# A change to a kernel

A Trainium2 kernel in Tile. Each change is traced through the code before it is run; then its result is given, and at the end why.

## The inputs

From the reference program:

~~~python
D_MODEL = 2048
BATCH = 1
SEQ = 256
DEPTH = 1
N_MEM = 256
D_MIX = D_MODEL
GROUP_W = D_MIX // 4
GLA_HEADS = 4
GLA_DV = GROUP_W // GLA_HEADS
GLA_DK = GLA_DV // 2
GLA_QK = GLA_HEADS * GLA_DK
GLA_V = GLA_HEADS * GLA_DV
GLA_RANK = 16
GLA_GATE_NORM = 16.0
GLA_CHUNK = 64
FNET_GROUPS = 4
FNET_CH = GROUP_W // FNET_GROUPS
HY_W = GROUP_W
HY_ORDER = 2
HY_BANDS = 16
HY_EMB = 2 * HY_BANDS + 1
HY_FFN = 64
HY_DECAY_SLOW = -math.log(1e-2) / 1.5
HY_DECAY_FAST = -math.log(1e-2) / 0.3
SC_W = GROUP_W
SHORT_W = 3
IN_SPLITS = (GLA_QK, GLA_QK, GLA_V, GLA_V, 2 * GLA_RANK, GROUP_W, 3 * HY_W, 3 * SC_W)
D_IN = 2 * GLA_QK + 2 * GLA_V + 2 * GLA_RANK + GROUP_W + 3 * HY_W + 3 * SC_W
XA_HEADS = 4
XA_HD = D_MODEL // XA_HEADS
D_FF = ((8 * D_MODEL // 3 + 255) // 256) * 256
EPS = 1e-6
DEPTH_2 = 2
CHUNK = 64
Q_BLOCK = 128
N_A = DEPTH_2 // 2
N_B = DEPTH_2 - N_A
CONV_E = D_MODEL
CONV_WIDTH = 31
DIFF_HEADS = 8
DIFF_HEAD_DIM = 128
DIFF_V = DIFF_HEADS * 2 * DIFF_HEAD_DIM
def setup_inputs(seed=0):
    out = dict(first_inputs(seed))
    for name, value in second_inputs(seed + 1).items():
        if name != "x":
            out[name + "_2"] = value
    return out
def setup_inputs(seed=0):
    import zlib
    import numpy as np
    out = dict(_drawn_inputs(seed))
    spreads = {}
    factors = {'gla_gk_b': 4.565,
     'gla_norm_g': 8.0,
     'hy_ffn_b1': 8.0,
     'hy_ffn_b2': 7.66,
     'hy_sin_freq': 8.0,
     'grp_norm_g': 3.203,
     'mem_norm_g': 8.0,
     'a_norm_g_2': 4.831,
     'a_dw_b_2': 2.892,
     'a_ln_g_2': 6.014,
     'a_ln_b_2': 6.394,
     'kv_norm_g_2': 5.857,
     'k_norm_g_2': 8.0,
     'b_norm_g_2': 6.071,
     'b_q_norm_g_2': 8.0,
     'b_subln_g_2': 8.0}
    for name, (base, spread) in spreads.items():
        noise = np.random.default_rng([zlib.crc32(name.encode()), seed]).standard_normal(out[name].shape)
        drawn = base * np.exp(spread * noise) if base else spread * noise
        out[name] = __import__('jax').numpy.asarray(drawn.astype(out[name].dtype))
    for name, factor in factors.items():
        out[name] = (out[name] * factor).astype(out[name].dtype)
    return out
~~~

## The kernel

This version passes the check below. Parts that the changes do not touch are left out, as marked.

~~~python
import math
from contextlib import ExitStack
import numpy as np
import concourse.bass as bass
import concourse.tile as tile
from concourse import mybir
from concourse._compat import with_exitstack
F32 = mybir.dt.float32
R32 = mybir.dt.float32r
I32 = mybir.dt.int32
AF = mybir.ActivationFunctionType
ALU = mybir.AluOpType
AX = mybir.AxisListType
P = 128
D = 2048
S = 256
DFF = 5632
EPS = 1e-6
TAPS = 31
NARROW = 2
LAM_INIT = 0.8 - 0.6 * math.exp(-0.3 * (2 - 1))
NEG = -3.0e38
IN_CHUNKS = (("hv", 2080), ("hx1", 2592), ("hx2", 3104), ("qk", 0), ("v", 512), ("g", 1024),
             ("f", 1568), ("sc", 4128), ("sh", 4640), ("sb", 3616))
LR0 = 1536
VEC = (("n0", 16), ("n1", 16), ("n2", 16), ("mem", 16), ("fin", 16), ("an", 16), ("kvn", 16), ("bn", 16),
       ("dwb", 16), ("lng", 16), ("lnb", 16), ("glag", 1), ("grp", 12), ("hyw", 36), ("scw", 12),
       ("kng", 1), ("qng", 1), ("subg", 2), ("hb1", 1), ("hb2", 1), ("hfr", 1), ("dww", TAPS * 16))
VOFF = {}
_o = 0
for _n, _c in VEC:
    VOFF[_n] = _o
    _o += _c
NVEC = _o
@with_exitstack
def two_block_kernel(ctx: ExitStack, tc: tile.TileContext, io: dict, dbg=None, stop=None):
    nc = tc.nc
    PS = bass.MemoryType.PSUM
    cpool = ctx.enter_context(tc.tile_pool(name="cpool", bufs=1))
    gpool = ctx.enter_context(tc.tile_pool(name="gpool", bufs=30))
    wpool = ctx.enter_context(tc.tile_pool(name="wpool", bufs=6))
    spool = ctx.enter_context(tc.tile_pool(name="spool", bufs=2))
    accp = ctx.enter_context(tc.tile_pool(name="accp", bufs=4, space=PS))
    auxp = ctx.enter_context(tc.tile_pool(name="auxp", bufs=4, space=PS))
    count = [0]
    def g(shape, dt=F32, name="g"):
        count[0] += 1
        return gpool.tile([P] + shape, dt, tag="g", name=f"{name}_{count[0]}")
    def small(shape, name, bufs=6):
        count[0] += 1
        return spool.tile([P] + shape, F32, tag=name, name=f"{name}_{count[0]}", bufs=bufs)
    def const(shape, name, dt=F32):
        return cpool.tile(shape, dt, tag=name, name=name)
    def act(out, in_, func=AF.Copy, **kw):
        nc.scalar.activation(out=out, in_=in_, func=func, **kw)
    def tt(out, a, b, op, eng=None):
        (eng or nc.vector).tensor_tensor(out=out, in0=a, in1=b, op=op)
    def stt(out, a, s, b, op0, op1):
        nc.vector.scalar_tensor_tensor(out=out, in0=a, scalar=s, in1=b, op0=op0, op1=op1)
    def ts(out, a, s1, op0, s2=None, op1=None):
        if op1 is None:
            nc.vector.tensor_scalar(out=out, in0=a, scalar1=s1, scalar2=None, op0=op0)
        else:
            nc.vector.tensor_scalar(out=out, in0=a, scalar1=s1, scalar2=s2, op0=op0, op1=op1)
    def mm(out, lhsT, rhs, start=True, stop=True):
        nc.tensor.matmul(out, lhsT=lhsT, rhs=rhs, start=start, stop=stop)
    def mm3(out, a, b, start=True, stop=True):
        mm(out, a[0], b[0], start, False)
        mm(out, a[0], b[1], False, False)
        mm(out, a[1], b[0], False, stop)
    def at_(pair, *idx):
        return tuple(x[idx] for x in pair)
    def tr(out, in_, n=P):
        nc.tensor.transpose(out, in_, ident[:n, :n])
    def rsqrt(out, t, name, pause=1):
        u = small(list(t.shape[1:]), "ru" + name)
        if pause:
            yield pause
        act(u, t, AF.Sqrt)
        if pause:
            yield pause
        nc.vector.reciprocal(out=out, in_=u)
        stt(u, out, -0.5, out, ALU.mult, ALU.mult)
        tt(u, u, t, ALU.mult)
        stt(out, u, 1.5, out, ALU.add, ALU.mult)
    def rstd(out, ss, n, name, pause=1):
        t = small(list(ss.shape[1:]), "rt" + name)
        ts(t, ss, 1.0 / n, ALU.mult, EPS, ALU.add)
        yield from rsqrt(out, t, name, pause)
    def sumsq(out, x):
        j = small([512], "junk", 1)
        act(j[:, : x.shape[-1]], x, AF.Square, accum_out=out)
    ident = const([P, P], "ident")
    vec = const([P, NVEC], "vec")
    negt = const([P, 2], "negt")
    ind = const([P, 2], "ind")
    hyw1 = const([33, 64], "hyw1")
    hyw2 = const([64, 64], "hyw2")
    ones = const([P, 1], "ones")
    neglam = const([P, 1], "neglam")
    ga = const([P, 16], "ga")
    r = {k: const([P, 2], "r_" + k) for k in ("x", "mem", "q", "qk", "f", "b")}
    r34 = const([P, 2, 2], "r_34")
    r["h3"], r["h34"] = r34[:, 0, :], r34[:, 1, :]
    def V(name, i=0, n=P):
        o = VOFF[name] + i
        return vec[:n, o : o + 1]
    tasks = []
    banks = [4]
    done = set()
    def spawn(gen, beside=False):
        tasks.append([gen, 0, beside])
    def take(n):
        while banks[0] < n:
            yield
        banks[0] -= n
        count[0] += 1
        return [auxp.tile([P, 512], F32, tag="aux", name=f"aux{count[0]}_{i}") for i in range(n)]
    def give(n):
        banks[0] += n
    def until(*names):
        while not all(n in done for n in names):
            yield
    def step():
        turns = 2 if "mixers" not in done else 3
        for t in list(tasks):
            if t[1] > 0:
                t[1] -= 1
                continue
            if t[2] and not turns:
                continue
            try:
                w = next(t[0])
                t[1] = (w or 1) - 1
                if w and t[2]:
                    turns -= 1
            except StopIteration:
                tasks.remove(t)
    LH = {}
    def transpose_chunk(ps, x):
        for b in range(2):
            pv = ps[b].rearrange("p (q t) -> p q t", q=2)
            for q in range(2):
                for t in range(2):
                    tr(pv[:, q, t * P : (t + 1) * P], x[:, t, (2 * b + q) * P : (2 * b + q + 1) * P])
    def split_from(name, j, srcs, gains=None):
        hi = g([4, S], R32, "hi")
        lo = g([4, S], R32, "lo")
        if gains is None:
            for b in range(2):
                h = hi[:, 2 * b : 2 * b + 2, :]
                act(h, srcs[b])
                tt(lo[:, 2 * b : 2 * b + 2, :], srcs[b], h.bitcast(F32), ALU.subtract)
        else:
            for k in range(4):
                src = srcs[k // 2][:, k % 2, :]
                act(hi[:, k, :], src, scale=gains[k])
                stt(lo[:, k, :], src, gains[k], hi[:, k, :].bitcast(F32), ALU.mult, ALU.subtract)
        LH[name, j] = (hi, lo)
    def parts_of(src, shape, name, gain=None, n=P):
        pair = g(shape, R32, name + "h"), g(shape, R32, name + "l")
        put_parts(pair, src, gain, n)
        return pair
    def put_parts(pair, src, gain=None, n=P):
        hi, lo = pair[0][:n], pair[1][:n]
        if gain is None:
            act(hi, src)
            tt(lo, src, hi.bitcast(F32), ALU.subtract)
        else:
            act(hi, src, scale=gain)
            stt(lo, src, gain, hi.bitcast(F32), ALU.mult, ALU.subtract)
    def halves(ps):
        return [p.rearrange("p (q t) -> p q t", q=2) for p in ps]
    def to_lhs(x, *targets):
        ps = yield from take(2)
        transpose_chunk(ps, x)
        for name, j, gains in targets:
            split_from(name, j, halves(ps), gains)
        give(2)
    units = []
    def chunk(lhs, w, kunits, done_cb, n=512):
        box = {}
        res = []
        for i, (j, u) in enumerate(kunits):
            res.append(dict(lhs=(lhs, j), w=w, u=u, box=box, first=i == 0, last=i == len(kunits) - 1,
                            cb=done_cb, n=n))
        return res
    def narrow(lhs, w, us, done_cb):
        box = {}
        return [dict(lhs=(lhs, 2 * i), w=w, u=u, box=box, first=i == 0, last=i == 1, cb=done_cb, n=256)
                for i, u in enumerate(us)]
    def pair_order(a, b):
        return a[:-1] + b[:-1] + a[-1:] + b[-1:]
    RAW, AHEAD = 3, 2
    WARM, ROWS0 = 14, 2
    CONV_STEP, LAG1, LAG2 = 13, 2, 2
    split_at = [0]
    dma_at = [0]
    raws = {}
    parts = {}
    def emit_dma(i):
        u = units[i]
        if i == 0:
            t = wpool.tile([P, 4, 512], F32, tag="raw", name="raw0", bufs=RAW)
            for h in range(2):
                nc.sync.dma_start(out=t[:, 2 * h : 2 * h + 2, :], in_=io[u["w"]][u["u"]][:, 2 * h : 2 * h + 2, :])
            raws[i] = t
            return
        if u["w"] == "lr":
            return
        t = wpool.tile([P, 4, 512], F32, tag="raw", name=f"raw{i}", bufs=RAW)
        nc.sync.dma_start(out=t, in_=io[u["w"]][u["u"]])
        raws[i] = t
    def emit_split(h):
        i, hf = divmod(h, 2)
        u = units[i]
        if dma_at[0] <= i:
            emit_dma(i)
            dma_at[0] = i + 1
        if u["w"] == "lr":
            if hf == 0:
                lrw = g([16, 32], name="lrw")
                nc.gpsimd.dma_start(out=lrw, in_=io["lrw"])
                ab = g([16, 2, 32], R32, name="lrs")
                act(ab[:, :, 0, :], lrw)
                tt(ab[:, :, 1, :], lrw, ab[:, :, 0, :].bitcast(F32), ALU.subtract)
                parts[i, 0] = ab
            return
        src = raws[i][:, 2 * hf : 2 * hf + 2, :]
        a = wpool.tile([P, 2, 512], R32, tag="wh", name=f"wh{h}")
        b = wpool.tile([P, 2, 512], R32, tag="wl", name=f"wl{h}")
        act(a, src)
        tt(b, src, a.bitcast(F32), ALU.subtract, u.get("eng"))
        parts[i, hf] = (a, b)
        if hf == 1:
            del raws[i]
    def ahead(h):
        h = min(h, 2 * len(units))
        while split_at[0] < h:
            emit_split(split_at[0])
            split_at[0] += 1
            i = split_at[0] // 2
            while dma_at[0] < min(i + RAW, len(units)):
                emit_dma(dma_at[0])
                dma_at[0] += 1
    def emit_mm(i, hf):
        u = units[i]
        box = u["box"]
        if u["first"] and hf == 0:
            box["ps"] = [accp.tile([P, 512], F32, tag="acc", name=f"acc{i}_{t}") for t in range(2)]
        ps = box["ps"]
        if u["w"] == "lr":
            if hf:
                return
            w = parts.pop((i, 0)).rearrange("p k a n -> p k (a n)")
            for k in range(16):
                for e, x in enumerate(LH["x", k // 4]):
                    mm(ps[0][:64, :S], w[:, k, :], x[:, k % 4, :], k + e == 0, k + e == 16)
            return
        wh, wl = parts.pop((i, hf))
        if u["n"] == 256:
            wh, wl = (w.rearrange("p k (a n) -> p (k a) n", a=2) for w in (wh, wl))
            ks = [(u["lhs"][1] + hf, q, q) for q in range(4)]
        else:
            ks = [(u["lhs"][1], 2 * hf + q, q) for q in range(2)]
        n = u["n"]
        for e, (j, k, q) in enumerate(ks):
            hi, lo = LH[u["lhs"][0], j]
            f = u["first"] and hf == 0 and e == 0
            l = u["last"] and hf == 1 and e == len(ks) - 1
            for t in range(2):
                o = ps[t][:, :n]
                a, b = hi[:, k, t * P : (t + 1) * P], lo[:, k, t * P : (t + 1) * P]
                mm(o, a, wh[:, q, :], f, False)
                mm(o, a, wl[:, q, :], False, False)
                mm(o, b, wh[:, q, :], False, l)
    def late(u):
        yield from until("r x")
        u["cb"](u["box"]["ps"])
    def run():
        for i, u in enumerate(units):
            l, j = u["lhs"]
            keys = [(l, j)] if u["n"] == 512 else [(l, j), (l, j + 1)] if u["n"] == 256 else [(l, k) for k in range(4)]
            n = 0
            while not all(k in LH for k in keys):
                step()
                n += 1
                assert n < 200, (keys, u["w"], i, [t[0].__name__ for t in tasks])
            for hf in range(2):
                emit_mm(i, hf)
                ahead(int(2 * i + hf + 1 + 2 * AHEAD))
            if u["last"]:
                if "r x" in done:
                    u["cb"](u["box"]["ps"])
                else:
                    spawn(late(u))
            step()
        n = 0
        while tasks:
            step()
            n += 1
            if stop is not None and n > 60:
                break
            assert n < 500, [t[0].__name__ for t in tasks]
    def scaled(ps, rr, func=AF.Copy, name="ev", n=512):
        o = g([2, n], name=name)
        for t in range(2):
            act(o[:, t, :], ps[t][:, :n], func, scale=rr[:, t : t + 1])
        return o
    X = {}
    MIX = {}
    def load_chunk(src, c, name):
        o = g([2, 512], name=name)
        nc.gpsimd.dma_start(out=o, in_=io[src].rearrange("(t p) d -> p t d", p=P)[:, :, c * 512 : (c + 1) * 512])
        return o
    class Rows:
        def __init__(self, key, eng):
            self.key, self.eng, self.acc = key, eng, None
        def add(self, raw):
            act(raw, raw, AF.Square)
            if self.acc is None:
                self.acc = raw
            else:
                tt(self.acc, self.acc, raw, ALU.add, self.eng)
        def finish(self):
            acc, key = self.acc, self.key
            for n in (2, 1):
                tt(acc[:, 0:n, :], acc[:, 0:n, :], acc[:, n : 2 * n, :], ALU.add, self.eng)
            yield 1
            (ps,) = yield from take(1)
            for t in range(2):
                mm(ps[:, t : t + 1], acc[:, 0, t * P : (t + 1) * P], ones)
            ss = small([2], "ss" + key, 1)
            nc.vector.tensor_copy(ss, ps[:, 0:2])
            give(1)
            yield from rstd(r[key], ss, D, key, 0 if key == "x" else 1)
            if key == "x":
                ts(r["qk"], r["x"], 0.125, ALU.mult)
                done.add("r x")
    def finish_stats(ss, out, n, key):
        s2 = small([2, 2], "s2" + key, 1)
        tt(s2, ss[:, 0:2, :], ss[:, 2:4, :], ALU.add)
        s1 = small([2], "s1" + key, 1)
        tt(s1, s2[:, 0, :], s2[:, 1, :], ALU.add)
        yield from rstd(out, s1, n, key)
    def load_rows(src, j, q=None):
        raw = g([4, S], name="raw" + src)
        (q or nc.gpsimd).dma_start(out=raw, in_=io[src][:, 4 * j : 4 * j + 4, :])
        return raw
    def operand(raw, name, gains, j):
        rv = raw.rearrange("p (a q) t -> p a q t", a=2)
        split_from(name, j, [rv[:, 0], rv[:, 1]], gains)
    def mem_operands():
        yield from until("in sc")
        rows = Rows("mem", nc.gpsimd)
        raws = [load_rows("memT", j) for j in range(2)]
        yield from until("in sh")
        for j in range(4):
            raw = raws.pop(0)
            operand(raw, "mem", [V("mem", 4 * j + k) for k in range(4)], j)
            rows.add(raw)
            if j < 2:
                raws.append(load_rows("memT", j + 2))
            yield 1
        yield from rows.finish()
    def mix_done(y, grp, gains):
        ss = small([2], "ssg%d" % grp, 1)
        for t in range(2):
            sumsq(ss[:, t : t + 1], y[:, t, :])
        yield 1
        rr = small([2], "rg%d" % grp, 1)
        yield from rstd(rr, ss, 512, "g%d" % grp)
        for t in range(2):
            act(y[:, t, :], y[:, t, :], scale=rr[:, t : t + 1])
        yield 1
        yield from to_lhs(y, ("mix", grp, gains))
    def short_conv(x, wname, wbase):
        ps = yield from take(2)
        transpose_chunk(ps, x)
        hv = halves(ps)
        y = g([4, S], name="scy")
        for k in range(4):
            w = [V(wname, (wbase + k) * 3 + j) for j in range(3)]
            src = hv[k // 2][:, k % 2, :]
            act(y[:, k, :], src, scale=w[1])
            stt(y[:, k, 1:S], src[:, 0 : S - 1], w[0], y[:, k, 1:S], ALU.mult, ALU.add)
            stt(y[:, k, 0 : S - 1], src[:, 1:S], w[2], y[:, k, 0 : S - 1], ALU.mult, ALU.add)
        give(2)
        yield 2
        ps = yield from take(2)
        for t in range(2):
            for k in range(4):
                tr(ps[t][:, k * P : (k + 1) * P], y[:, k, t * P : (t + 1) * P])
        return ps
    def hyena_short(i):
        n = ("hv", "hx1", "hx2")[i]
        yield 1
        ps = yield from short_conv(MIX.pop(n), "hyw", 4 * i)
        o = g([2, 512], name=n + "c")
        for t in range(2):
            act(o[:, t, :], ps[t])
        give(2)
        MIX[n + "c"] = o
        done.add(n + "c")
    def reduce_sin(out, x, n):
        k = g([S], name="sk")
        magic = 12582912.0
        ts(k[:n], x, 1.0 / (2 * math.pi), ALU.mult, magic, ALU.add)
        ts(k[:n], k[:n], magic, ALU.subtract)
        c1 = 6.28125
        c2 = float(np.float32(2 * math.pi - c1).view(np.uint32) & np.uint32(0xFFFFF000))
        c2 = float(np.array([int(c2)], np.uint32).view(np.float32)[0])
        c3 = 2 * math.pi - c1 - c2
        for c in (c1, c2, c3):
            stt(x, k[:n], -c, x, ALU.mult, ALU.add)
        lim = 3.1415925
        ts(x, x, lim, ALU.min, -lim, ALU.max)
        act(out, x, AF.Sin)
    def hyena_filter():
        def loaded(shape, name, src, n=P):
            raw = g(shape, name=name)
            nc.sync.dma_start(out=raw[:n], in_=src)
            yield 2
            return parts_of(raw[:n], shape, name, n=n)
        featT = g([S], name="featT")
        nc.sync.dma_start(out=featT[:33], in_=io["featT"])
        w3 = []
        for o in range(2):
            w3.append((yield from loaded([2, 512], "hyw3", io["hyw3"][:, o], 64)))
        hprev = None
        for layer in range(2):
            (ps,) = yield from take(1)
            if layer == 0:
                mm(ps[:64, :S], hyw1, featT[:33])
            else:
                mm(ps[:64, :S], hyw2, hprev[:64])
            x = g([S], name="sx")
            ts(x[:64], ps[:64, :S], V("hb1" if layer == 0 else "hb2", 0, 64), ALU.add, V("hfr", 0, 64), ALU.mult)
            give(1)
            h = g([S], name="sh")
            reduce_sin(h[:64], x[:64], 64)
            hprev = h
            yield 1
        hp = parts_of(hprev[:64], [S], "shp", n=64)
        fqs = g([2, 512], name="fq")
        fz = yield from loaded([2, 512], "fz", io["fz"])
        MIX["fz"] = fz
        for o in range(2):
            dec = g([2, 512], name="dec")
            nc.sync.dma_start(out=dec, in_=io["decay"][o : o + 1, :].partition_broadcast(P))
            sk = small([512], "skip", 1)
            nc.sync.dma_start(out=sk[0:1], in_=io["skip"][o : o + 1, :])
            yield 2
            act(dec, dec, AF.Abs)
            hh = [g([2, 512], name="hh%d" % d) for d in range(2)]
            for d in range(2):
                ps = yield from take(2)
                for t in range(2):
                    mm3(ps[t], at_(hp, slice(0, 64), slice(t * P, (t + 1) * P)), at_(w3[o], slice(0, 64), d))
                for t in range(2):
                    act(hh[d][:, t, :], dec[:, d, :], AF.Exp, scale=negt[:, t : t + 1])
                    tt(hh[d][:, t, :], ps[t], hh[d][:, t, :], ALU.mult)
                give(2)
                yield 1
            nc.vector.memset(hh[1][0:1, 0, :], 0.0)
            a = g([2, 512], name="fa")
            tt(a, hh[0], hh[1], ALU.add)
            tt(a[0:1, 0, :], a[0:1, 0, :], sk[0:1], ALU.add)
            tt(hh[1], hh[0], hh[1], ALU.subtract)
            ap = parts_of(a, [2, 512], "fa")
            yield 1
            dp = parts_of(hh[1], [2, 512], "fd")
            yield 1
            fre = g([2, 512], name="fre")
            fp = g([2, 512], name="fp")
            fq = fqs[:, o, :]
            def freq(ps, c0, x):
                for k in range(2):
                    mm3(ps, at_(fz, slice(None), k, slice(c0, c0 + P)), at_(x, slice(None), k), k == 0, k == 1)
            for b in range(2):
                ps = yield from take(2)
                freq(ps[0], b * P, ap)
                freq(ps[1], 256 + b * P, dp)
                act(fre[:, b, :], ps[0])
                act(fp[:, b, :], ps[1])
                if b == 0:
                    act(fq, ps[0])
                    nc.vector.memset(fp[0:1, 0, :], 0.0)
                give(2)
                yield 1
            (ps,) = yield from take(1)
            freq(ps, 256, ap)
            act(fq[0:1, :], ps[0:1, :])
            give(1)
            MIX["filt", o] = (fre, fp, fq)
            done.add("filt%d" % o)
            yield 1
            if o == 0:
                MIX["iz"] = yield from loaded([4, S], "iz", io["iz"])
                done.add("iz")
    def long_conv(z, o):
        fre, fp, fq = MIX.pop(("filt", o))
        fz = MIX["fz"]
        zp = parts_of(z, [2, 512], "z")
        yield from until("iz")
        iz = MIX["iz"]
        out = yield from take(2)
        yield 1
        for b in range(2):
            ps = yield from take(2)
            for q in range(2):
                for k in range(2):
                    mm3(ps[q], at_(fz, slice(None), k, slice(q * 256 + b * P, q * 256 + (b + 1) * P)),
                        at_(zp, slice(None), k), k == 0, k == 1)
            yr = g([2, 512], name="yraw")
            tmp = g([2, 512], name="ytmp")
            tt(yr[:, 0, :], ps[0], fre[:, b, :], ALU.mult)
            tt(yr[:, 1, :], ps[0], fp[:, b, :], ALU.mult)
            tt(tmp[:, 0, :], ps[1], fp[:, b, :], ALU.mult)
            tt(tmp[:, 1, :], ps[1], fq if b == 0 else fre[:, b, :], ALU.mult)
            give(2)
            tt(yr[:, 0, :], yr[:, 0, :], tmp[:, 0, :], ALU.subtract)
            tt(yr[:, 1, :], yr[:, 1, :], tmp[:, 1, :], ALU.add)
            yield 1
            yp = parts_of(yr, [2, 512], "yp")
            yield 1
            for t in range(2):
                for q in range(2):
                    mm3(out[t], at_(iz, slice(None), 2 * q + b, slice(t * P, (t + 1) * P)), at_(yp, slice(None), q),
                        b + q == 0, b + q == 2)
        return out
    def hyena():
        yield from until("hvc", "hx1c", "filt0")
        ps = yield from long_conv(MIX.pop("hvc"), 0)
        x1 = MIX.pop("hx1c")
        for t in range(2):
            tt(x1[:, t, :], ps[t], x1[:, t, :], ALU.mult)
        give(2)
        yield from until("hx2c", "filt1")
        ps = yield from long_conv(x1, 1)
        x2 = MIX.pop("hx2c")
        for t in range(2):
            tt(x2[:, t, :], ps[t], x2[:, t, :], ALU.mult)
        give(2)
        MIX.pop("fz")
        MIX.pop("iz")
        done.add("hyena")
        yield from mix_done(x2, 2, [V("grp", 4 + k) for k in range(4)])
    def gla():
        yield from until("gla in", "hyena")
        gl = g([8, P], name="gl")
        nc.sync.dma_start(out=gl, in_=io["gl"])
        gkw = g([2, 512], name="gkw")
        nc.sync.dma_start(out=gkw[:64, 0, :], in_=io["gkw"])
        nc.sync.dma_start(out=gkw[:, 1, :], in_=io["gkb"].partition_broadcast(P))
        yield 2
        glm, gmask = gl[:, 0:6], gl[:, 6:8]
        glr = g([6, P], R32, "glr")
        act(glr, glm)
        indr = small([2], "indr", 1).bitcast(R32)
        act(indr, ind)
        qk, v, sg, lr = (MIX.pop(k) for k in ("qk", "v", "g", "lr"))
        ps = yield from take(2)
        gk = g([2, 512], name="gk")
# ... lines 565 to 595 left out
        def times(kind, src, t):
            ev = e[kind][:, t, :].rearrange("p (h d k) -> p h d k", h=4, d=2)
            tt(ev, ev, src[:, t].unsqueeze(2).to_broadcast([P, 4, 2, 64]), ALU.mult)
        for t in range(2):
            gv = [x[:, t, :].rearrange("p (h d k) -> p h d k", h=4, d=2) for x in gp]
            for m in range(3):
# ... lines 602 to 611 left out
                elif m == 1:
                    act(e["eb"][:, t, :], ps, AF.Exp)
                    times("eb", q4, t)
                else:
                    act(e["el"][:, t, :], ps, AF.Exp)
                    times("el", k4, t)
# ... lines 618 to 620 left out
        def S_(n):
            return st[n // 2][:, n % 2, :]
# ... lines 623 to 723 left out
    def shortconv():
        p = MIX.pop("sp")
        yield 1
        ps = yield from short_conv(p, "scw", 0)
        y = g([2, 512], name="yd")
        for t in range(2):
            act(y[:, t, :], ps[t])
        give(2)
        yield from until("in sb")
        tt(y, y, MIX.pop("sb"), ALU.mult)
        yield 1
        yield from mix_done(y, 3, [V("grp", 8 + k) for k in range(4)])
    def in_done(name):
        def cb(ps):
            rx = r["x"]
            if name == "g":
                MIX[name] = scaled(ps, rx, AF.Silu, name)
                done.add("gla in")
            elif name == "qk":
                o = g([2, 512], name="qk")
# ... lines 744 to 751 left out
            elif name == "sh":
# ... lines 753 to 756 left out
                spawn(shortconv(), True)
            else:
                MIX[name] = scaled(ps, rx, name=name)
            if name in ("hv", "hx1", "hx2"):
                spawn(hyena_short(("hv", "hx1", "hx2").index(name)), True)
            if name == "f":
                spawn(fnet(), True)
            done.add("in " + name)
        return cb
    for c, (name, _) in enumerate(IN_CHUNKS):
        units += chunk("x", "w_in", [(j, 4 * c + j) for j in range(4)], in_done(name))
        if name == "qk":
            units += [dict(lhs=("x", 0), w="lr", u=0, box={}, first=True, last=True, cb=in_done("lr"), n=32)]
    KT, VM = {}, {}
    def key_done(h):
        def task(k):
            yield 1
            ps = yield from take(2)
            transpose_chunk(ps, k)
            o = g([4, S], name="KT")
            for b in range(2):
                act(o[:, 2 * b : 2 * b + 2, :], halves(ps)[b])
            give(2)
            KT[h] = o
        def cb(ps):
            spawn(task(scaled(ps, r["mem"], name="k")))
        return cb
    def val_done(h):
        def cb(ps):
            VM[h] = scaled(ps, r["mem"], name="VM")
        return cb
    for c in range(8):
        units += chunk("mem", "w_xkv", [(j, 4 * c + j) for j in range(4)], key_done(c) if c < 4 else val_done(c - 4))
    SSX = {}
    def residual(key, nxt, j):
        def task():
            yield 1
            for t in range(2):
                sumsq(SSX[key][:, j, t : t + 1], X[j][:, t, :])
            yield from to_lhs(X[j], *nxt(j))
            if j == 3:
                yield from finish_stats(SSX[key], r[key], D, key)
                if key == "q":
                    done.add("mixers")
                    ts(r["qk"], r["q"], 512 ** -0.5, ALU.mult)
        def cb(ps):
            if j == 0:
                SSX[key] = small([4, 2], "ss" + key, 1)
            for t in range(2):
                tt(X[j][:, t, :], X[j][:, t, :], ps[t], ALU.add)
            spawn(task())
        return cb
    def load_x():
        for c in range(4):
            X[c] = load_chunk("x", c, "X")
            yield 1
    def out_first(ps):
        pass
    MIXORD = (2, 1, 3, 0)
# ... lines 816 to 862 left out
    def q_done(h):
        def cb(ps):
            spawn(head(h, scaled(ps, r["qk"], name="q")))
        return cb
# ... lines 867 to 871 left out
    GU = {}
    def gate_done(j):
        def cb(ps):
            GU[j] = scaled(ps, r["f"], AF.Silu, "gate")
        return cb
    def up_done(j):
        def task():
            yield 1
            yield from to_lhs(GU.pop(j), ("act", j, None))
        def cb(ps):
            for t in range(2):
                stt(GU[j][:, t, :], ps[t], r["f"][:, t : t + 1], GU[j][:, t, :], ALU.mult, ALU.mult)
            spawn(task())
        return cb
    def gate_up(j):
        return (chunk("ff", "w_gate_up", [(k, 4 * j + k) for k in range(4)], gate_done(j))
                + chunk("ff", "w_gate_up", [(k, 4 * (11 + j) + k) for k in range(4)], up_done(j)))
    def add_only(c):
        def cb(ps):
            for t in range(2):
                tt(X[c][:, t, :], X[c][:, t, :], ps[t], ALU.add)
        return cb
# ... lines 894 to 919 left out
        def cb(ps):
            if c == 0:
                SSX["h3"] = small([4, 2], "ssh3", 1)
                SSX["h34"] = small([4, 2], "ssh34", 1)
            for t in range(2):
                tt(X[c][:, t, :], X[c][:, t, :], ps[t], ALU.add)
            spawn(task())
# ... lines 927 to 935 left out
    CV, ZT = {}, {}
    bst = small([2, 8, 6], "bst", 1)
    def a_done(c, n=512):
        def cb(ps):
            CV["a", c] = scaled(ps, r["h34"], name="a", n=n)
        return cb
    YQ = []
    conv_busy = [0]
    def conv_load(y, c0):
        (ps,) = yield from take(1)
        pv = ps.rearrange("p (q t) -> p q t", q=2)
        for q in range(2):
            for t in range(2):
                tr(pv[:, q, t * P : (t + 1) * P], y[:, t, c0 + q * P : c0 + (q + 1) * P])
        return pv
    def conv_feed():
        for i in range(8):
            while ("y", i) not in CV:
                yield
            if i < 2 * NARROW or i % 2 == 0:
                yield LAG1
            while len(YQ) > 1:
                yield 1
            y, c0 = CV.pop(("y", i))
            pv = yield from conv_load(y, c0)
            YQ.append((i // 2, i % 2, pv))
    def conv():
        left = CONV_STEP
        for n in range(8):
            while not YQ:
                yield 1
                left = CONV_STEP
# ... lines 968 to 973 left out
            for s in range(1, TAPS):
                for q in range(2):
                    if not left:
                        yield 1
                        left = CONV_STEP
# ... lines 979 to 985 left out
    def conv_back(c, half, acc):
        yield LAG2 if c + half < 4 else 1
        (ps,) = yield from take(1)
        if half == 0:
# ... lines 990 to 998 left out
        give(1)
        done.add("conv%d" % (2 * c + half))
    def b_done(c, n=512):
        def cb(ps):
            s = scaled(ps, r["h34"], AF.Sigmoid, "sig", n)
            a = CV.pop(("a", c))
            tt(a, a, s, ALU.mult)
            for i in range(n // 256):
                CV["y", c + i] = (a, 256 * i)
        return cb
    def z_done(c):
        def task(z):
            yield 1
            ps = yield from take(2)
            transpose_chunk(ps, z)
            o = g([4, S], name="zT")
            for b in range(2):
                act(o[:, 2 * b : 2 * b + 2, :], halves(ps)[b])
            give(2)
            ZT[c] = o
        def cb(ps):
            spawn(task(scaled(ps, r["h34"], AF.Silu, "z")))
        return cb
    def layer_norm():
        yield from until(*["conv%d" % c for c in range(8)])
        mv = small([2, 2], "mv", 1)
        for t in range(2):
# ... lines 1026 to 1033 left out
        for c in range(5):
            if c < 4:
# ... lines 1036 to 1040 left out
                give(2)
                while c not in ZT:
                    yield 1
                tt(o, o, ZT.pop(c), ALU.mult)
            if prev is not None:
                ov = prev.rearrange("p (a q) t -> p a q t", a=2)
                split_from("ao", c - 1, [ov[:, 0], ov[:, 1]])
# ... lines 1048 to 1059 left out
    def kvb(j):
        return [("kv", j, [V("kvn", 4 * j + k) for k in range(4)]), ("b", j, [V("bn", 4 * j + k) for k in range(4)])]
    for c in range(4):
        units += chunk("ao", "a_w_out", [(j, 4 * c + j) for j in range(4)], residual("b", kvb, c))
    KB, VB, QB, OB = {}, {}, {}, {}
    def lam():
        bl = g([2, 2, P], name="bl")
        nc.gpsimd.dma_start(out=bl, in_=io["lam"].partition_broadcast(P))
        yield 1
        tt(bl[:, :, 0, :], bl[:, :, 0, :], bl[:, :, 1, :], ALU.mult)
        s = small([2], "lams", 1)
        nc.vector.tensor_reduce(out=s, in_=bl[:, :, 0, :], axis=AX.X, op=ALU.add)
        act(s, s, AF.Exp)
        tt(neglam, s[:, 1:2], s[:, 0:1], ALU.subtract)
        ts(neglam, neglam, LAM_INIT, ALU.subtract)
    def qk_done(c, into, gain, scale):
        def task(x):
# ... lines 1077 to 1089 left out
            if into is QB:
                o = g([4, S], R32, "qTh"), g([4, S], R32, "qTl")
                for b in range(2):
                    put_parts(at_(o, slice(None), slice(2 * b, 2 * b + 2)), halves(ps)[b], gain)
            else:
                o = g([4, S], name="kT")
                for b in range(2):
# ... lines 1097 to 1101 left out
        def cb(ps):
            spawn(task(scaled(ps, r["b"], name="qk")), True)
        return cb
    def vb_done(c):
        def cb(ps):
            VB[c] = scaled(ps, r["b"], name="VB")
        return cb
    def diff_pair(c):
        q, k = QB.pop(c), parts_of(KB.pop(c), [4, S], "kp")
        o = g([2, 512], name="ob")
        left = [2]
        yield 1
        v = []
        spawn(diff_head(c, 0, q, k, v, o, left), True)
        yield 2
        spawn(diff_head(c, 1, q, k, v, o, left), True)
        v += parts_of(VB.pop(c), [2, 512], "vp")
    def diff_head(c, hh, q, k, v, o, left):
# ... lines 1120 to 1166 left out
        left[0] -= 1
        if not left[0]:
            OB[c] = o
    def zb_done(c):
        def task(z):
            while c not in OB:
                yield 1
            o = OB.pop(c)
            tt(o, o, z, ALU.mult)
            yield 1
            yield from to_lhs(o, ("bo", c, [V("subg", k % 2) for k in range(4)]))
        def cb(ps):
            spawn(task(scaled(ps, r["b"], AF.Silu, "zb")))
        return cb
# ... lines 1181 to 1188 left out
    def last_done(c):
        def cb(ps):
            ov = io["out"].rearrange("(t p) d -> p t d", p=P)
            for t in range(2):
                tt(X[c][:, t, :], X[c][:, t, :], ps[t], ALU.add)
                nc.sync.dma_start(out=ov[:, t, c * 512 : (c + 1) * 512], in_=X[c][:, t, :])
        return cb
    bo = [chunk("bo", "b_w_out", [(j, 4 * c + j) for j in range(4)], last_done(c)) for c in range(4)]
    units += pair_order(bo[0], bo[1]) + bo[2] + bo[3]
    def at(n, gen, beside=False):
        def later():
            yield n
            yield from gen
        spawn(later(), beside)
    if stop is not None:
        del units[stop:]
    with tc.manual_schedule():
# ... lines 1206 to 1210 left out
        wps = auxp.tile([P, 512], F32, tag="aux", name="warm")
# ... lines 1212 to 1224 left out
        def starts():
            nc.sync.dma_start(out=vec[:, n0 + 16 :], in_=io["vec"][:, n0 + 16 :])
            for t, n in ((ident, "ident"), (negt, "negt"), (ind, "ind"), (hyw1, "hyw1"), (hyw2, "hyw2")):
                nc.sync.dma_start(out=t, in_=io[n])
            rows = Rows("x", nc.vector)
            yield ROWS0
            for j in range(4):
                rows.add(xr[j])
                if j == 1:
                    yield 1
            yield from rows.finish()
            tt(ga, vec[:, VOFF["fin"] : VOFF["fin"] + 16], vec[:, VOFF["an"] : VOFF["an"] + 16], ALU.mult)
# ... lines 1237 to 1246 left out
        run()
        if dbg is not None:
            dbg(locals())
def _units(w, cols=None):
    k, n = w.shape
    return np.ascontiguousarray(
        w.reshape(k // 512, 4, P, n // 512, 512).transpose(3, 0, 2, 1, 4)).reshape(-1, P, 4, 512)
def _col(v):
    return v.reshape(-1, P).T
# ... lines 1256 to 1291 left out
def _arrays(inp):
    a = {k: np.asarray(v) for k, v in inp.items()}
    o = {}
    x, mem = a["x"][0], a["mem"][0]
    o["x"], o["mem"] = x, mem
    for n, v in (("xT", x), ("memT", mem)):
        o[n] = np.ascontiguousarray(v.T.reshape(16, P, S).transpose(1, 0, 2))
    w = a["w_in"][0]
# ... lines 1300 to 1310 left out
    def put(name, v):
        vec[: v.shape[0], VOFF[name] : VOFF[name] + v.shape[1]] = v
    ng = a["norm_g"][0]
    for i in range(3):
        put("n%d" % i, _col(ng[i]))
    for n, k in (("mem", "mem_norm_g"), ("fin", "final_norm_g"), ("an", "a_norm_g_2"), ("kvn", "kv_norm_g_2"),
                 ("bn", "b_norm_g_2"), ("dwb", "a_dw_b_2"), ("lng", "a_ln_g_2"), ("lnb", "a_ln_b_2"),
                 ("glag", "gla_norm_g"), ("grp", "grp_norm_g"), ("kng", "k_norm_g_2"), ("qng", "b_q_norm_g_2"),
# ... lines 1319 to 1341 left out
def kernel(**inputs):
    import concourse.bacc as _bacc
    from concourse.bass_utils import run_bass_kernel_spmd as _run
    arrays = _arrays(inputs)
    nc = _bacc.Bacc("TRN2", target_bir_lowering=False, num_devices=1)
    io = {n: nc.dram_tensor(f"in_{n}_dram", v.shape, mybir.dt.from_np(v.dtype), kind="ExternalInput").ap()
          for n, v in arrays.items()}
    io["out"] = nc.dram_tensor("out_0_dram", (S, D), F32, kind="ExternalOutput").ap()
    with tile.TileContext(nc) as tc:
        two_block_kernel(tc, io)
    r = _run(nc, [{f"in_{n}_dram": v for n, v in arrays.items()}], core_ids=[0])
    return r.results[0]["out_0_dram"].reshape(1, S, D)
~~~

## The check

Each version is built for the chip and then run in the instruction-level simulator with its race detector on. The run must end, and the outputs must be finite and agree with the reference within bounds. A version can fail by a data race, a semaphore race, a deadlock, NaN or inf, wrong values, a read of memory that it has not written, or a refusal by the build. The simulator fills memory that was never written with NaN and refuses most reads of bytes that still belong to an earlier tile. Tile gives a tile its slot at its first write; tiles of one tag take their slots in the order in which the code first writes them, while other ready work may be reordered; a deadlock over slots is found when the kernel is built. The race detector takes semaphore waits and drains, with what follows from them, as order. Queue order serves between TensorE's matmuls and transposes, except in the row-tile case below; on another engine it does not order a compute instruction's write after an earlier compute instruction's read, whatever the distance. It also counts as data races, when nothing orders them, two engines on one PSUM bank and 32-partition quadrant, reads included; two matmuls from different row tiles of one tiling mode into one bank and quadrant; and two Pool instructions in which different Q7 cores both read or both write the same 16 partitions, the cores being counted from each operand's start partition. A wait on an engine's compute instruction covers its earlier compute instructions. Most reads of SBUF or PSUM bytes last written under another tensor's name are refused, padding included.

## Change 1, to the kernel above

~~~diff
--- before.py
+++ after.py
@@ -192,6 +192,7 @@
     def pair_order(a, b):
         return a[:-1] + b[:-1] + a[-1:] + b[-1:]
     RAW, AHEAD = 3, 2
+    MEMY = (2, 2)
     WARM, ROWS0 = 14, 2
     CONV_STEP, LAG1, LAG2 = 13, 2, 2
     split_at = [0]
@@ -326,7 +327,7 @@
             acc, key = self.acc, self.key
             for n in (2, 1):
                 tt(acc[:, 0:n, :], acc[:, 0:n, :], acc[:, n : 2 * n, :], ALU.add, self.eng)
-            yield 1
+            yield 1 if key == "x" else MEMY[1]
             (ps,) = yield from take(1)
             for t in range(2):
                 mm(ps[:, t : t + 1], acc[:, 0, t * P : (t + 1) * P], ones)
@@ -361,7 +362,7 @@
             rows.add(raw)
             if j < 2:
                 raws.append(load_rows("memT", j + 2))
-            yield 1
+            yield MEMY[0]
         yield from rows.finish()
     def mix_done(y, grp, gains):
         ss = small([2], "ssg%d" % grp, 1)
~~~

### Trace

1. The diff, hunk by hunk.
 - Hunk 1 adds the Python tuple `MEMY = (2, 2)`, a step-count constant that touches no buffer.
 - Hunk 2, in `Rows.finish`, changes `yield 1` to `yield 1 if key == "x" else MEMY[1]`. It moves the later emission of the column-sum matmuls (one aux bank), `ss` and `r[key]`.
 - Hunk 3, in `mem_operands`, changes `yield 1` to `yield MEMY[0]`. It moves the emission of each `operand(...)` after the first (g tiles hi and lo) and of its `rows.add`.

2. Meaning of a yield. `step()` runs `w = next(t[0])` and then `t[1] = (w or 1) - 1`. A yield of 1 leaves 0, so the task resumes in the next step. A yield of 2 leaves 1, so one step is spent on `t[1] -= 1` and the task resumes two steps later. The conditional parses as `yield (1 if key == "x" else 2)`, so the "x" row statistics keep their pace.

3. Fixed points on the unit side. `run()` emits the two halves of a unit, calls `u["cb"]` if the unit is last, then calls `step()` once. The order in `IN_CHUNKS` ends "sc", "sh", "sb", each with four units. Then come the `"mem"` chunks from `for c in range(8)`, the first with `key_done(0)`. Let step 0 be the step after the last "sh" unit, whose callback does `done.add("in " + name)`. The "sb" units then own steps 1 to 4, and mem chunk 0 owns steps 5, 6, 7 and 8. The callback of chunk 0 runs just before step 8.

4. Does a mem unit find its operand? The wait is `while not all(k in LH for k in keys)`. After the change `operand` for j = 0, 1, 2, 3 is emitted at steps 0, 2, 4 and 6. The units with j = 0 to 3 are emitted before steps 5, 6, 7 and 8. Each key is present by then: j = 3 is set at step 6 and needed after step 7. So the wait inserts no extra `step()` calls, and the count of step 3 stands.

5. The raw tiles. `raws` begins with loads 0 and 1; loads 2 and 3 are appended at trips j = 0 and j = 1, and `pop(0)` takes them in order. Trip j = 3 pops load 3 and leaves the list empty. `rows.add` squares in place after `operand` has read the raw tile, as before. Nothing changes here except duration. Whether the longer hold strains the 30 slots of tag "g" cannot be totalled from the printed lines.

6. When is `r["mem"]` first written? Before the change: trips at steps 0, 1, 2 and 3; `finish` starts at step 4 with the two adds; after `yield 1`, step 5 does `take(1)`, the two matmuls, the copy to `ss`, and `rstd` up to the first pause of `rsqrt`. Step 6 emits the Sqrt and step 7 emits `nc.vector.reciprocal(out=out, in_=u)` into `r["mem"]`. The callback precedes step 8, so the write came first by a single step, provided no bank wait or turn limit held it.

7. After the change: trips at steps 0, 2, 4 and 6; the `yield` of trip 3 resumes at step 8, where `finish` emits the adds. `MEMY[1]` = 2 resumes at step 10: `take(1)`, matmuls, `ss`. Sqrt follows at step 11, and the reciprocal into `r["mem"]` at step 12. Any wait in `take`, or a turn limit if the task was spawned beside, only makes that later.

8. Who reads `r["mem"]`, and when? `key_done(0)`'s `cb` is `spawn(task(scaled(ps, r["mem"], name="k")))`. The argument `scaled(...)` is evaluated at once, in the callback: `act(o[:, t, :], ps[t][:, :n], func, scale=rr[:, t : t + 1])`. Is there a guard? `late` waits only for "r x", done long before, and the callback takes no `until` on the mem statistics. So the read is emitted before step 8 and the first write at step 12.

9. Could tracking repair the order? Tile derives dependencies from emission order, so the early read gains no edge from a later write; the write instead becomes a successor of the read. `r["mem"]` is `const([P, 2], "r_mem")`, and no other printed line writes it. Lines 1206 to 1246 are partly left out and are not guessed at. The second chunk's callback comes before step 12 as well, so `key_done(1)` also reads early.

10. Weighing. The x statistics, the operand keys and the raw list hold. The certain fault, on every schedule, is the ScalarE activation taking its `[P, 1]` scale from `r_mem` bytes that nothing has written. NaN in the keys would be a consequence met after that read. The forecast is a read of never-written memory.

Verdict before the run: it reads memory that it has not written, or goes out of bounds (chance of passing: 4 in 100).

### Result

The version read memory that it had not written, or went out of bounds.

~~~text
RuntimeError: Attempt to read data for sbuf tensor r_mem_83 (id: 16) accessed memory that's uninitialized
~~~

## Trying a fix

Steps 6 to 8 already found it: `r_mem_83` in the message is `r["mem"]`, read uninitialized by the `scaled` of `key_done(0)`. A repair must hold callbacks of "mem" units until `finish` has written it, without a new chunk claiming held `acc` slots; both waits belong in `run`.

~~~diff
--- before.py
+++ after.py
@@ -276,7 +276,9 @@
                 mm(o, a, wl[:, q, :], False, False)
                 mm(o, b, wh[:, q, :], False, l)
-    def late(u):
-        yield from until("r x")
+    held = [0]
+    def late(u, need):
+        yield from until(need)
         u["cb"](u["box"]["ps"])
+        held[0] -= 1
     def run():
         for i, u in enumerate(units):
@@ -288,12 +290,16 @@
                 n += 1
                 assert n < 200, (keys, u["w"], i, [t[0].__name__ for t in tasks])
+            while u["first"] and held[0] > 1:
+                step()
             for hf in range(2):
                 emit_mm(i, hf)
                 ahead(int(2 * i + hf + 1 + 2 * AHEAD))
             if u["last"]:
-                if "r x" in done:
+                need = "r mem" if l == "mem" else "r x"
+                if need in done:
                     u["cb"](u["box"]["ps"])
                 else:
-                    spawn(late(u))
+                    held[0] += 1
+                    spawn(late(u, need))
             step()
         n = 0
@@ -338,5 +344,5 @@
             if key == "x":
                 ts(r["qk"], r["x"], 0.125, ALU.mult)
-                done.add("r x")
+            done.add("r " + key)
     def finish_stats(ss, out, n, key):
         s2 = small([2, 2], "s2" + key, 1)
~~~

Chunks 0 and 1 now wait for "r mem", set at step 12 after the last write of `r["mem"]`. Together they hold the four `acc` slots, and the new loop keeps chunk 2 from starting while both are held. The two key tasks may then ask for all four aux banks at once, but `take` waits. The remaining risk is the 30 slots of tag "g", with the raw tiles held longer by the change; the deferred keys add no tile over the printed schedule. Chance of passing: 83 in 100.

The patched version passed the check.

The run confirms that mem callbacks waiting for "r mem" pass the check; no chip ran it. The patch cures the early read and keeps `MEMY = (2, 2)`, but gives up emitting the first key scalings at once: two chunks can hold all four `acc` slots. On the step count the loop on `held[0]` never turns, and no run tested it alone. "A repair must hold callbacks" is too strong: yields of 1 put the write at step 7, though they undo the change.

## Why change 1 failed

The deciding rule, no read of unwritten bytes, is the check's; the early read itself is in the code. In the kernel before the change only one step of margin protected it, the reciprocal at step 7 against a callback just before step 8, since `late` waited for "r x" alone. A chip would be harmed (not run): the keys would be scaled by whatever bytes SBUF held.

The trace in hindsight. The decisive step is 8, resting on steps 6 and 7. Recounted, these hold, as do the trips at 0, 2, 4, 6 and the second callback before step 12 (chunk 1 owns steps 9 to 12). One step is false in a detail: step 9 says that no other printed line writes `r["mem"]` beside its `const`, but `rsqrt` writes it twice, by the reciprocal and by its last line, `stt(out, u, 1.5, out, ALU.add, ALU.mult)`. Both come after the early read, so the forecast is untouched. Bank waits or a turn limit, as step 7 says, could only delay the write. The g-slot question of step 5 is answered by the builds: a deadlock over slots is found when the kernel is built, the version of change 1 got past its build to the refused read, and the patched version, which keeps the slower trips, passed. How `mem_operands` is spawned is in left-out lines, so the exact step numbers lean on it.

To carry over. When a change slows a cooperatively stepped task, count its steps to the first write of each tile that another callback reads, and check whether that callback waits for the write or only happens to come later.
